# A change to a kernel

A Trainium2 kernel in raw Bass. Each change is traced through the code before it is run; then its result is given, and at the end why.

## The inputs

From the reference program:

~~~python
D_MODEL = 1024
BATCH = 1
SEQ = 512
DEPTH = 1
HEAD_DIM = 64
N_ATTN_HEADS = 8
ATTN_WIDTH = N_ATTN_HEADS * HEAD_DIM
N_SGU_GROUPS = 8
SGU_GROUP_DIM = 64
SGU_WIDTH = N_SGU_GROUPS * SGU_GROUP_DIM
MIX_WIDTH = ATTN_WIDTH + SGU_WIDTH
IN_WIDTH = 3 * ATTN_WIDTH + 2 * SGU_WIDTH
DILATION_PATTERNS = ((128, 1), (512, 4), (2048, 16))
SGU_CHUNK = 128
ROPE_THETA = 500000.0
ROT_DIM = HEAD_DIM // 4
N_GROUPS = 4
EXPERTS_PER_GROUP = 8
TOP_K = 2
EXPERT_FF = 256
LN_EPS = 1e-5
NEG_INF = -1e30
DEEPNORM_ALPHA = (2 * DEPTH) ** 0.25
DEEPNORM_BETA = (8 * DEPTH) ** -0.25
DEPTH_2 = 2
GRID_W = 64
CTX_LEN = 256
N_EVEN = (DEPTH_2 + 1) // 2
N_ODD = DEPTH_2 // 2
EPS = 1e-6
ROPE_BASE = 10000.0
CHUNK = 128
Q_BLOCK = 128
RET_HEADS = 8
RET_DK = 64
RET_DV = 64
RET_WIDTH = RET_HEADS * RET_DV
SSD_HEADS = 8
SSD_HEADDIM = 64
SSD_INNER = SSD_HEADS * SSD_HEADDIM
SSD_GROUPS = 2
SSD_STATE = 128
SSD_CONV = 5
CONV_CH = SSD_INNER + 2 * SSD_GROUPS * SSD_STATE
MLA_HEADS = 16
def setup_inputs(seed=0):
    out = dict(first_inputs(seed))
    for name, value in second_inputs(seed + 1).items():
        if name != "x":
            out[name + "_2"] = value
    return out
def setup_inputs(seed=0):
    import zlib
    import numpy as np
    out = dict(_drawn_inputs(seed))
    spreads = {}
    factors = {'sgu_ln_b': 7.937,
     'b_group': 8.0,
     'b_expert': 8.0,
     'ssd_conv_b_2': 6.224,
     'ssd_d_2': 8.0,
     'ssd_norm_w_2': 8.0,
     'ret_gn_w_2': 8.0,
     'mla_q_norm_w_2': 8.0,
     'mla_kv_norm_w_2': 8.0,
     'final_norm_w_2': 2.79}
    for name, (base, spread) in spreads.items():
        noise = np.random.default_rng([zlib.crc32(name.encode()), seed]).standard_normal(out[name].shape)
        drawn = base * np.exp(spread * noise) if base else spread * noise
        out[name] = jnp.asarray(drawn.astype(out[name].dtype))
    for name, factor in factors.items():
        out[name] = (out[name] * factor).astype(out[name].dtype)
    return out
~~~

## The kernel

This version passes the check below. Parts that the changes do not touch are left out, as marked.

~~~python
import numpy as np
import concourse.bass as bass
from concourse import mybir
P = 128
F32 = mybir.dt.float32
F32R = mybir.dt.float32r
I32 = mybir.dt.int32
U32 = mybir.dt.uint32
NTILE = 24
ALU = mybir.AluOpType
ACT = mybir.ActivationFunctionType
AX = mybir.AxisListType.X
S_, D = 512, 1024
# ... lines 14 to 19 left out
def constants():
# ... lines 21 to 34 left out
    v = dict(ident=np.eye(P), ones=np.ones((P, P)), U=le, L=le.T, SL=(i[:, None] > i[None, :]),
# ... lines 36 to 38 left out
             iot=np.tile(i, (P, 1)), tid=i[:, None] + P * np.arange(4)[None, :],
# ... lines 40 to 47 left out
FOLLOWS = dict(
# ... lines 49 to 67 left out
    token_ids=("selected", 1), conv_w=("wsp_m", 1), log_a=("conv_w", 1), cums_used=("log_a", 1), neg_cum=("cums_used", 1))
class Lane:
    def __init__(self, e, own):
        self.e, self.own, self.passed, self.raised, self.tally, self.last = e, own, {}, {}, {}, None
    def wait_ge(self, sig, value):
        if value > 0 and sig.base + value > self.passed.get(sig.sem.name, 0):
            self.e.wait_ge(sig.sem, sig.base + value)
            self.passed[sig.sem.name] = sig.base + value
    def settle(self):
        if self.last:
            self.wait_ge(*self.last)
    def up(self, ins, sig):
        sig = sig or self.own
        assert sig.before is None or self.raised[sig.before[0]] == sig.before[1]
        n = self.raised[sig.name] = self.raised.get(sig.name, 0) + 1
        self.last = (sig, n)
        return ins.then_inc(sig.sem, 1)
    def tt(self, dst, a, b, op, inc=None):
        return self.up(self.e.tensor_tensor(dst, a, b, op), inc)
    def ts(self, dst, a, s1, s2, op0, op1=None, inc=None):
        if op1 is None:
            return self.up(self.e.tensor_scalar(dst, a, s1, None, op0), inc)
        return self.up(self.e.tensor_scalar(dst, a, s1, s2, op0, op1), inc)
    def stt(self, dst, a, s, b, op0, op1, inc=None):
        return self.up(self.e.scalar_tensor_tensor(dst, a, s, b, op0, op1), inc)
    def red(self, dst, a, op, neg=False, inc=None):
        return self.up(self.e.tensor_reduce(dst, a, AX, op, negate=neg), inc)
    def recip(self, dst, a, inc=None):
        return self.up(self.e.reciprocal(dst, a), inc)
    def copy(self, dst, src, inc=None):
        return self.up(self.e.tensor_copy(dst, src), inc)
    def fn(self, dst, src, f, inc=None, **kw):
        return self.up(self.e.activation(dst, src, f, **kw), inc)
    def cast(self, dst, src, inc=None):
        return self.up(self.e.copy(dst, src), inc)
    def mul(self, dst, src, by, inc=None):
        return self.up(self.e.mul(dst, src, by), inc)
    def acc(self, out, pairs, inc=None):
        for k, (l, r) in enumerate(pairs):
            ins = self.e.matmul(out, l, r, start=k == 0, stop=k == len(pairs) - 1)
        if inc:
            self.up(ins, inc)
    def each(self, outs, inc=None):
        for o, l, r in outs:
            ins = self.e.matmul(o, l, r, start=True, stop=True)
        if inc:
            self.up(ins, inc)
    def turns(self, pairs, ident, inc):
        for o, i_ in pairs:
            ins = self.e.transpose(o, i_, ident[0:i_.shape[0], 0:i_.shape[0]])
        self.up(ins, inc)
class Chain:
    def __init__(self, lane):
        self.lane = lane
    def tt(self, *a, **k):
        self.lane.settle()
        return self.lane.tt(*a, **k)
    def ts(self, *a, **k):
        self.lane.settle()
        return self.lane.ts(*a, **k)
    def stt(self, *a, **k):
        self.lane.settle()
        return self.lane.stt(*a, **k)
    def red(self, *a, **k):
        self.lane.settle()
        return self.lane.red(*a, **k)
    def recip(self, *a, **k):
        self.lane.settle()
        return self.lane.recip(*a, **k)
    def copy(self, *a, **k):
        self.lane.settle()
        return self.lane.copy(*a, **k)
# ... lines 140 to 142 left out
class Signal:
    def __init__(self, name, sem, base, before=None):
        self.name, self.sem, self.base, self.before = name, sem, base, before
class Sems:
    def __init__(self, nc, follows):
        self.nc, self.follows, self.had = nc, follows, {}
    def __call__(self, name):
        if name not in self.had:
            if name in self.follows:
                before, total = self.follows[name]
                sig = self(before)
                self.had[name] = Signal(name, sig.sem, sig.base + total, (before, total))
            else:
                self.had[name] = Signal(name, self.nc.alloc_semaphore(f"s_{name}"), 0)
        return self.had[name]
def bc(ap, n):
    return ap.unsqueeze(2).to_broadcast([P, ap.shape[1], n])
# ... lines 160 to 166 left out
def program(nc, A, out):
    S = Sems(nc, FOLLOWS)
# ... lines 169 to 171 left out
    PS = nc.alloc_psum_tensor("PS", [P, 4096], F32)
    def bk(i, n=512, at_=0):
        return PS[:, 512 * i + at_:512 * i + at_ + n]
# ... lines 175 to 180 left out
    MIX, MIXr = at("MIX", E0 + 6144, 6144), at("MIXr", E0 + 6144, 6144, F32R)
# ... lines 182 to 191 left out
    C, o = {}, 0
    for n, w in CONST:
        C[n] = con[:, o:o + w]
        o += w
    ident, ones, iot = C["ident"], C["ones"], C["iot"]
# ... lines 197 to 204 left out
    U = []
    def piece(src, freed, hi=None):
        U.append(dict(src=src, k=src.shape[0] // P, n=src.shape[1], freed=freed, hi=hi, hi_free=None, ord=None))
# ... lines 208 to 298 left out
    def fetch(s, n, *after):
        u = U[n]
        if n >= 4:
            s.wait_ge(*U[n - 4]["freed"])
        for x in after:
            s.wait_ge(*x)
        s.e.dma_start(cut(u, u["raw"]), u["src"].rearrange("(k p) n -> p k n", p=P)).then_inc(S(f"piece{u['slot']}").sem, 16)
    def landed(x, n):
        x.wait_ge(S(f"piece{U[n]['slot']}"), U[n]["turn"])
# ... lines 308 to 320 left out
    def parts(p, n):
        p.wait_ge(S("low"), U[n]["ord"])
        return cut(U[n], U[n]["hi"]), cut(U[n], U[n]["low"])
    def ask(v):
        v.wait_ge(S("val"), v.raised[S("arg").name])
    def answer(a, dst, src, f, **kw):
        a.wait_ge(S("arg"), a.raised.get(S("val").name, 0) + 1)
        a.fn(dst, src, f, inc=S("val"), **kw)
    def count(x, name):
        return x.raised.get(S(name).name, 0)
    def rope(v, x, heads, width, r0, half, cs, sn, u, w, inc):
# ... lines 332 to 336 left out
        v.tt(uu, xr, cs.unsqueeze(1).unsqueeze(1).to_broadcast(shape), ALU.mult)
        v.tt(ww, xr, sn.unsqueeze(1).unsqueeze(1).to_broadcast(shape), ALU.mult)
        v.settle()
        v.tt(xr[:, :, 0, :], uu[:, :, 0, :], ww[:, :, 1, :], ALU.subtract)
        v.tt(xr[:, :, 1, :], uu[:, :, 1, :], ww[:, :, 0, :], ALU.add, inc=inc)
    def ln_dve(v, x, n, g, b, eps, scratch, inc):
# ... lines 343 to 349 left out
        c.ts(rs, mv[:, 1:2], eps, None, ALU.add, inc=S("arg"))
        ask(v)
        v.recip(rs, rs)
        c.ts(x, x, mv[:, 0:1], rs, ALU.subtract, ALU.mult)
        c.tt(x, x, g, ALU.mult)
        c.tt(x, x, b, ALU.add, inc=inc)
# ... lines 356 to 358 left out
    early = [[gate[:, :], AT[:, 4096:6144]], [R[:, 8192:10240], MIX[:, 0:2048]]]
# ... lines 360 to 373 left out
    def ada_pe(p, c):
        if c < 24:
            w, b, q = ada_weights(p, c), ada_bank(c // 12), c % 12
            p.wait_ge(S("bcol"), 1)
            for i in range(2):
                for j in range(4):
                    k = 2 * j + i
                    ins = p.e.matmul(PS[32 * j:32 * j + 32, 512 * b:512 * b + 512], cTv[:, k, 22 - 2 * q:54 - 2 * q], w[k // 4][:, k % 4, :],
                                     start=q == 0 and i == 0, stop=q == 11 and i == 1)
            p.up(ins, S("ada_row"))
        if c in (12, 24):
            p.wait_ge(S("ada_copy"), c // 12)
            p.each([(bk(ada_bank(c // 12 - 1), 24, 24 * b), arow[:, 128 * b:128 * b + 128], sel24[:, 0:24]) for b in range(4)], S("ada_T"))
    def ada_act(a, c):
        if c in (11, 23):
            a.wait_ge(S("ada_row"), c + 1)
            a.wait_ge(S("ada_T"), c // 12)
            a.cast(arow, bk(ada_bank(c // 12)), inc=S("ada_copy"))
    def ada_dve(v, c):
        if c in (12, 24):
            l = c // 12 - 1
            cut4 = lambda x: x.rearrange("p (c b) -> p c b", b=4)
            v.wait_ge(S("ada_T"), l + 1)
            for b in range(4):
                v.tt(adav[l].rearrange("p (c b) s -> p c b s", b=4)[:, :, b, :], bk(ada_bank(l), 24, 24 * b).rearrange("p (c s) -> p c s", s=2),
                     cut4(bcol[:, 48 * l:48 * l + 48])[:, :, b].unsqueeze(2).to_broadcast([P, 12, 2]), ALU.add)
            v.settle()
            for q in (8, 32):
                v.ts(adav[l][:, q:q + 8, :], adav[l][:, q:q + 8, :], 1.0, None, ALU.add, inc=S("ada_add") if q == 32 else None)
# ... lines 403 to 440 left out
        a.fn(cond, cond, ACT.Silu, inc=S("cond"))
# ... lines 442 to 444 left out
    def begin_dve(v):
# ... lines 446 to 448 left out
        v.red(sel24, ident.rearrange("p (j n) -> p n j", n=32), ALU.add)
        v.copy(cTv[:, :, 22:24], bk(0, 16).rearrange("p (s k) -> p k s", s=2))
        v.copy(bcol, bk(0, 96, 16), inc=S("bcol"))
        for k in range(8):
            v.wait_ge(S("x_high"), k + 1)
            v.tt(xL[:, k, :], bk((k + 1) % 8), xH[:, k, :].bitcast(F32), ALU.subtract, inc=S("x_low"))
    def angles_dve(v):
        two_pi = 2.0 * float(np.pi)
        c1 = 6.28125
        c2 = float(np.float32(np.floor((two_pi - c1) * 2.0 ** 19) / 2.0 ** 19))
        c3 = two_pi - c1 - c2
        magic, pi = 12582912.0, 3.1415925
        v.wait_ge(S("in1"), 96)
        c = Chain(v)
        c.copy(posf, posi)
        c.tt(ang.rearrange("p (t f) -> p t f", t=4), bc(posf, 8), C["invf"].unsqueeze(1).to_broadcast([P, 4, 8]), ALU.mult)
        c.ts(kk, ang, 1.0 / two_pi, None, ALU.mult)
        c.ts(kk, kk, magic, None, ALU.add)
        c.ts(kk, kk, magic, None, ALU.subtract)
        c.stt(rr, kk, -c1, ang, ALU.mult, ALU.add)
        c.stt(rr, kk, -c2, rr, ALU.mult, ALU.add)
        c.stt(rr, kk, -c3, rr, ALU.mult, ALU.add)
        c.ts(rr, rr, pi, -pi, ALU.min, ALU.max, inc=S("arg"))
        c.ts(kk, rr, float(np.pi / 2), None, ALU.is_gt)
        c.ts(kk, kk, -two_pi, float(np.pi / 2), ALU.mult, ALU.add)
        ask(v)
        c.tt(rr, rr, kk, ALU.add)
        c.ts(rr, rr, pi, -pi, ALU.min, ALU.max, inc=S("arg"))
        ask(v)
# ... lines 478 to 483 left out
    mix1 = MIX[:, 0:2048].rearrange("p (t d) -> p t d", t=4)
    LNS1 = X[:, 448:464]
    def proj3(p, n, t, bank, aH_, aL_, inc):
        wh, wl = parts(p, n)
        ts_ = slice(128 * t, 128 * t + 128)
        p.acc(bk(bank, 256), three([(aH_[:, k, ts_], aL_[:, k, ts_]) for k in range(8)],
                                   [(wh[:, k, :], wl[:, k, :]) for k in range(8)]), inc=inc)
    def proj1_pe(p):
# ... lines 492 to 501 left out
        for n in range(10):
            for t in range(4):
# ... lines 504 to 507 left out
                if n < 8 and t % 2:
                    ada_pe(p, g // 2)
# ... lines 510 to 522 left out
    def proj1_act(a):
        high(a, W_IN[0])
        for n in range(10):
# ... lines 526 to 530 left out
            for t in range(4):
                g = 4 * n + t
                if n < 8 and t % 2:
                    ada_act(a, g // 2)
# ... lines 535 to 537 left out
                src = bk(g % 4, 256)
                if n < 4:
                    a.fn(ut[:, t, 256 * (n - 2):256 * (n - 2) + 256], src, ACT.Gelu, inc=S("act1"))
                elif n < 8:
                    i = g - 16
                    a.wait_ge(S("qk_T"), i - 1)
                    a.cast(tmp[t % 2][:, 0:256], src, inc=S("act1"))
                    if i:
                        turned_act(a, i - 1)
                else:
                    a.fn(vst[:, t, 256 * (n - 8):256 * (n - 8) + 256], src, ACT.Gelu, inc=S("act1"))
# ... lines 549 to 557 left out
    def proj1_dve(v):
        low(v, W_IN[0])
        def gated(t):
# ... lines 561 to 563 left out
            v.tt(z.rearrange("p (g d) -> p g d", g=8), bk(6 + t % 2).rearrange("p (g d) -> p g d", g=8), bc(bsp, 64), ALU.add)
            v.settle()
            v.tt(mix1[:, t, :], z, ut[:, t, :], ALU.mult, inc=S("gated"))
        for n in range(10):
            if n < 9:
                low(v, W_IN[n + 1])
            if n == 0:
                angles_dve(v)
                v.tt(wsp, wsp, C["L"].unsqueeze(1).to_broadcast([P, 8, 128]), ALU.mult, inc=S("wsp_m"))
            for t in range(4):
                g = 4 * n + t
                if n < 8 and t % 2:
                    ada_dve(v, g // 2)
                if n < 2:
                    v.wait_ge(S("proj1"), g + 1)
                    v.copy(vt[:, t, 256 * n:256 * n + 256], bk(g % 4, 256), inc=S("v_copy"))
# ... lines 580 to 587 left out
            if n == 8:
                for h in range(2):
                    v.wait_ge(S("wsp_T"), h + 1)
                    v.copy(wspT[:, 4 * h:4 * h + 4, :], bk(6 + h).rearrange("p (g t) -> p g t", g=4), inc=S("wsp_copy"))
                v.wait_ge(S("wsp_T"), 3)
                v.copy(bsp, bk(6, 8), inc=S("wsp_copy"))
# ... lines 594 to 596 left out
    probT = [ut, MIX[:, 2048:4096].rearrange("p (t d) -> p t d", t=4)]
# ... lines 598 to 601 left out
    def attn1_pe(p):
# ... lines 603 to 606 left out
        p.wait_ge(S("ada_add"), 1)
        c = 16
        for n in range(35):
# ... lines 610 to 616 left out
            if n >= 3 and units1[n - 3][1] == 3 and units1[n - 3][0] % 2:
# ... lines 618 to 620 left out
                for b in range(4):
                    for e in range(2):
                        h = 2 * hp + e
                        ins = p.e.matmul(PS[64 * e:64 * e + 64, 512 * 5 + 128 * b:512 * 6], vt[:, b, 64 * h:64 * h + 64],
                                         probT[e][:, b, 128 * b:512], start=b == 0, stop=b == 3)
                p.up(ins, S("o"))
# ... lines 627 to 632 left out
            if n in ADA_AT:
                ada_pe(p, c)
                c += 1
    def attn1_dve(v):
        c = 16
        for n in range(35):
            if n < 32:
# ... lines 640 to 645 left out
                v.stt(x[:, 0:w], bk(n % 3, w), 0.125, lnc[:, t, 0:w], ALU.mult, ALU.add, inc=S("masked"))
                v.settle()
                v.red(m, x[:, 0:w], ALU.max, neg=True, inc=S("top"))
            if 1 <= n <= 32:
# ... lines 650 to 652 left out
                v.recip(l, l)
                v.settle()
                v.ts(x, x, l, None, ALU.mult, inc=S("prob"))
            if n in ADA_AT:
                ada_dve(v, c)
                c += 1
    def attn1_act(a):
        a.wait_ge(S("gated"), 4)
        c = 16
        for n in range(35):
# ... lines 663 to 678 left out
            if n in ADA_AT:
                ada_act(a, c)
# ... lines 681 to 684 left out
    hT = MIX[:, 2048:6144].rearrange("p (k t) -> p k t", k=8)
    lg = X[:, 5120:5264].rearrange("p (t n) -> p t n", t=4)
    def out1_sp(s):
# ... lines 688 to 690 left out
        for j, nm in enumerate(("ln1_g", "ln1_b", "ln2_g", "ln2_b")):
# ... lines 692 to 697 left out
    def out1_pe(p):
# ... lines 699 to 704 left out
        def logits(t):
# ... lines 706 to 710 left out
            p.wait_ge(S("h1_T_copy"), 2 * t + 2)
            p.wait_ge(S("logit"), t)
            p.wait_ge(S("in3"), 176)
            p.acc(bk(3, 36), [(hT[:, k, 128 * t:128 * t + 128], wr[:, k, :]) for k in range(8)], inc=S("logit_m"))
        for c in range(2):
            w = [landed(p, W_O + 2 * c), landed(p, W_O + 2 * c + 1)]
            for t in range(4):
                g = 4 * c + t
                p.wait_ge(S("added1"), g - 2)
# ... lines 720 to 726 stand in the diff
            a.wait_ge(S("mix_T"), k + 1)
            a.cast(mT[:, 4 + k, :], bk((3, 5, 6)[k % 3]), inc=S("mix_T_copy"))
        def copies(t):
            for b in range(2):
                a.wait_ge(S("h1_T"), 2 * t + b + 1)
                a.cast(hT[:, 4 * b:4 * b + 4, 128 * t:128 * t + 128], bk(5 + b).rearrange("p (k t) -> p k t", k=4), inc=S("h1_T_copy"))
        for t in range(4):
# ... lines 734 to 740 stand in the diff
            v.wait_ge(S("logit_m"), t + 1)
            v.tt(lg[:, t, :], bk(3, 36), br, ALU.add, inc=S("logit"))
        v.wait_ge(S("in3"), 176)
        for c in range(2):
            for t in range(4):
                g = 4 * c + t
                hv = hl[:, t, 512 * c:512 * c + 512]
                v.wait_ge(S("out1"), g + 1)
                v.stt(hv, hv, ALPHA, bk(g % 3), ALU.mult, ALU.add, inc=S("added1"))
                if c:
# ... lines 751 to 757 stand in the diff
            g.wait_ge(S("h1"), t + 1)
            g.e.dma_start(h1d[128 * t:128 * t + 128, :], hl[:, t, :]).then_inc(S("h1_kept").sem, 16)
    wgu_all = A["w_gate_up"][0].rearrange("g e (k p) n -> (g e) p k n", p=P)
    wd_all = A["w_down"][0].rearrange("g e (k p) n -> (g e) p k n", p=P)
    NFIX, NMORE = 16, 15
    MORE_AT = NFIX
    eji = sm[:, 0:32].bitcast(I32)
    idx = sm[:, 224:272].bitcast(U32)
    tidx, didx = idx[:, 0:24], idx[:, 24:48]
# ... lines 767 to 796 stand in the diff
        v8 = lambda a: a.rearrange("p (t e) -> p t e", t=4)
        v4d = lambda a: a.rearrange("p (t g e) -> p t g e", t=4, g=4)
# ... lines 799 to 812 stand in the diff
        ohb = v4(oh).unsqueeze(3).to_broadcast([P, 4, 4, 8])
        c.tt(bv, el, ohb, ALU.mult)
        c.red(v8(es), big.rearrange("p (t g e) -> p t e g", t=4, g=4), ALU.add)
        m1, m2 = gm[:, 4:8], gm[:, 8:12]
        def first_of(dst, src, m):
            c.tt(v8(dst), v8(src), b4(m, 8), ALU.is_equal)
            c.tt(v8(kk8), v8(dst), C["rank8"].unsqueeze(1).to_broadcast([P, 4, 8]), ALU.mult)
            c.red(km[:, 4:8], v8(kk8), ALU.max)
            c.tt(v8(dst), v8(kk8), b4(km[:, 4:8], 8), ALU.is_equal)
        c.red(m1, v8(es), ALU.max)
        first_of(o1, es, m1)
# ... lines 824 to 896 stand in the diff
    XSLOT += [(X[:, 1024:3072], (S("h1"), 4))] + [(ring[:, a_:a_ + 2048], (S("ada_row"), 24)) for a_ in (4096, 6144, 0, 2048)]
    hg = [MIX[:, 4096:5120], MIX[:, 5120:6144], X[:, 0:1024]]
    yo = [MIX[:, 2048:3072], MIX[:, 3072:4096]]
    sil, ab, abT = ([MIX[:, a_ + 256 * j:a_ + 256 * j + 256] for j in range(2)] for a_ in (0, 512, 1024))
    aT = AT[:, :].rearrange("p (k t) -> p k t", k=8)
    hgT = [aT[:, :, 128 * j:128 * j + 128] for j in range(2)]
    hnb0 = [aT[:, :, 256 + 128 * j:384 + 128 * j] for j in range(2)]
    hnb6 = [MIX[:, 2688:3712], MIX[:, 1152:2176]]
    TILES = [x for i in range(8) for x in (2 * i, 2 * i + 1, MORE_AT + i)]
    at_tile = {n: j for j, n in enumerate(TILES)}
    def expert_slot(n, r):
        return XSLOT[6 * (n % 2) + r if n < MORE_AT else 12 + r % 2][0]
    def more_ready(n, third_):
        return S("w_more"), 32 * (3 * (n - MORE_AT) + third_ + 1)
# ... lines 911 to 915 left out
            s.wait_ge(S("up"), at_tile[n - 2] + 1)
# ... lines 917 to 922 left out
    def more_pieces(s, n, third_):
        if third_ == 1:
            s.wait_ge(S("up_half"), n - MORE_AT + 1)
        elif third_ == 2:
            s.wait_ge(S("up"), at_tile[n] + 1)
        elif n > MORE_AT:
            s.wait_ge(S("down"), 2 * at_tile[n - 1] + 2)
        else:
            s.wait_ge(*XSLOT[12][1])
            s.wait_ge(S("expert_ids"), 1)
        for e in range(2):
            o = 2 * (n - MORE_AT) + e
            if third_ == 0:
                MORE[o] = (s.e.value_load(eji[0:1, o:o + 1], min_val=0, max_val=31),
                           s.e.value_load(eji[0:1, 16 + o:17 + o], min_val=0, max_val=1))
# ... lines 938 to 942 left out
    def experts_sp(s):
        def some(n, rs):
            if n < MORE_AT:
# ... lines 946 to 949 left out
        for i in range(8):
            n = MORE_AT + i
# ... lines 952 to 956 left out
                s.wait_ge(S("up"), at_tile[14] + 1)
# ... lines 958 to 965 left out
    def experts_pool(g):
        g.wait_ge(S("logit"), 4)
        for x in hg:
            g.up(g.e.memset(x, 0.0), None)
        g.wait_ge(S("token_ids"), 1)
        g.settle()
        g.wait_ge(S("h1_kept"), 64)
        for j in range(NTILE + 5):
            if j < NTILE:
                n = TILES[j]
                g.wait_ge(S("rows_T"), 2 * (j - 2))
# ... lines 977 to 982 stand in the diff
                n = TILES[q]
                g.wait_ge(S("y_copy0"), q + 1)
                g.wait_ge(S("y_copy1"), q + 1)
                g.e.indirect_dma_start(yd, bass.IndirectOffsetOnAxis(didx[:, n:n + 1], 0), yo[q % 2], None,
                                       bounds_check=2 * S_ - 1, oob_is_err=False).then_inc(S(f"y_kept{q % 2}").sem, 16)
    def experts_pe(p):
        def rows(j):
            p.wait_ge(S(f"rows{j % 3}"), 16 * (j // 3 + 1))
# ... lines 991 to 995 left out
        def up(j, ks):
            n = TILES[j]
            for k in ks:
                for e in range(2):
                    w = expert_slot(n, 2 * (k // 4) + e).rearrange("p (k n) -> p k n", k=4)
                    ins = p.e.matmul(PS[64 * e:64 * e + 64, 512 * (2 + j % 2):512 * (3 + j % 2)],
                                     hgT[j % 2][:, k, 64 * e:64 * e + 64], w[:, k % 4, :], start=k == 0, stop=k == 7)
            p.up(ins, S("up" if ks[-1] == 7 else "up_half"))
        def down(j):
            n = TILES[j]
            p.wait_ge(S("hid_T_copy"), j + 1)
            p.wait_ge(*(more_ready(n, 2) if n >= MORE_AT else (S(f"w_down{n % 2}"), 32 * (n // 2 + 1))))
            w = [expert_slot(n, 4 + e).rearrange("p (k n) -> p k n", k=2) for e in range(2)]
            for c in range(2):
                p.wait_ge(S(f"y_copy{c}"), j)
                for f in range(2):
                    for e in range(2):
                        ins = p.e.matmul(PS[64 * e:64 * e + 64, 512 * (5 + c):512 * (6 + c)],
# ... lines 1014 to 1019 stand in the diff
            if j < NTILE:
                p.wait_ge(S("rowsA"), j + 1)
                p.wait_ge(S("rowsD"), j + 1)
                p.wait_ge(S("hidden"), j - 1)
                if n < MORE_AT:
                    p.wait_ge(S(f"w_up{n % 2}"), 64 * (n // 2 + 1))
                    up(j, range(8))
                else:
# ... lines 1028 to 1033 left out
            if n >= MORE_AT:
# ... lines 1035 to 1070 left out
    def experts_dve(v):
        def rows(j):
            v.wait_ge(S("rows_T"), 2 * j + 2)
            v.wait_ge(S("up"), j - 1)
            v.copy(hgT[j % 2][:, 4:8, :], bk(1).rearrange("p (k t) -> p k t", k=4), inc=S("rowsD"))
        rows(0)
        for j in range(NTILE + 1):
# ... lines 1078 to 1083 left out
            if j:
# ... lines 1085 to 1087 left out
                v.copy(yo[q % 2][:, 0:512], bk(5), inc=S("y_copy0"))
            if j < NTILE:
                v.wait_ge(S("hid_T"), j + 1)
                v.wait_ge(S("down"), 2 * (j - 1))
                v.copy(abT[j % 2], bk(4, 256), inc=S("hid_T_copy"))
# ... lines 1093 to 1104 left out
    def rstd_dve(v, t):
# ... lines 1106 to 1108 left out
        v.ts(ss[:, 6 + t:7 + t], ss[:, t:t + 1], 1.0 / D, EPS2, ALU.mult, ALU.add, inc=S("arg"))
        ask(v)
        v.recip(ss[:, 6 + t:7 + t], ss[:, 6 + t:7 + t])
# ... lines 1112 to 1115 left out
    def tail_pe(p, hn, b0, b1):
        n = count(p, "normed_T") // 2
        p.wait_ge(S("normed"), n + 1)
        for h, b in enumerate((b0, b1)):
# ... lines 1120 to 1125 left out
    def tail_dve(v, b0, dst, l, shift, scale, t, *after):
# ... lines 1127 to 1130 left out
        for j in range(4):
            v.ts(dst[:, j, :], bk(b0, 128, 128 * j), adav[l][:, 8 * scale + j, t // 4:t // 4 + 1],
                 adav[l][:, 8 * shift + j, t // 4:t // 4 + 1], ALU.mult, ALU.add, inc=S("tail_dve"))
    def tail_act(a, b1, dst, l, shift, scale, t, *after):
        n = count(a, "tail_act") // 4
        a.wait_ge(S("ada_add"), l + 1)
# ... lines 1137 to 1139 left out
        for j in range(4):
            k = 4 + j
            a.fn(dst[:, k, :], bk(b1, 128, 128 * j), ACT.Identity, inc=S("tail_act"),
                 scale=adav[l][:, 8 * scale + k, t // 4:t // 4 + 1], bias=adav[l][:, 8 * shift + k, t // 4:t // 4 + 1])
    cmb = [Z[:, a_:a_ + 1024] for Z, a_ in ((MIX, 4096), (MIX, 5120), (R, 9216), (R, 10240))]
# ... lines 1145 to 1149 left out
    cR = C["cosR"].rearrange("p (t f) -> p t f", t=4)
    sR = C["sinR"].rearrange("p (t f) -> p t f", t=4)
# ... lines 1152 to 1156 left out
    T6 = [i for i, (w, t) in enumerate(G6) if w != "v"]
    R6 = [i for i, (w, t) in enumerate(G6) if w != "v" and t < 4]
# ... lines 1159 to 1161 left out
    def qkv_pe(p):
        def project(i):
# ... lines 1164 to 1174 left out
            p.acc(bk(i % 4), [(aT[:, k, 128 * t:128 * t + 128], ws[k]) for k in range(8)], inc=S("proj6"))
# ... lines 1176 to 1200 left out
        for i in range(10, 18):
# ... lines 1202 to 1204 left out
            if i == 14:
                p.wait_ge(S("dt_w"), 1)
                for b, (t0, ln) in ((6, (0, 512)), (7, (512, 256))):
                    for r in range(2):
                        for j in range(4):
                            ins = p.e.matmul(PS[32 * j:32 * j + 32, 512 * b:512 * b + ln], dtw[:, 2 * j + r, :], aT[:, 2 * j + r, t0:t0 + ln],
                                             start=r == 0, stop=r == 1)
                    p.up(ins, S("dt_raw"))
# ... lines 1213 to 1220 left out
    def qkv_act(a):
        def copy(i):
            w, t = G6[i]
            a.wait_ge(S("proj6"), i + 1)
            if i == 0:
                a.wait_ge(S("down"), 2 * NTILE)
                a.wait_ge(S("normed_T"), 4)
            if w == "q":
                m = [j for j in T6 if G6[j][0] == "q" and G6[j][1] % 2 == t % 2 and j < i]
                if m:
                    a.wait_ge(S("qk6_T"), T6.index(m[-1]) + 1)
                a.cast(qtmp[t % 2], bk(i % 4), inc=S("proj6_copy"))
            elif w == "k":
                a.mul(rk[:, t, :], bk(i % 4), 0.125, inc=S("proj6_copy"))
            else:
                if t < 4:
                    a.wait_ge(S("combined"), 4)
                a.cast(rv[:, t, :], bk(i % 4), inc=S("proj6_copy"))
        def turned(i):
            m = T6.index(i)
            dst = (rqT, rkT)[G6[i][0] == "k"]
            t = G6[i][1]
            a.wait_ge(S("qk6_T"), m + 1)
            a.cast(dst[:, :, 128 * t:128 * t + 128], bk(4 + m % 2).rearrange("p (k t) -> p k t", k=4), inc=S("qk6_copy"))
# ... lines 1245 to 1252 left out
        copy(0)
        one(0)
        copy(1)
        turned(0)
        copy(2)
        one(1)
        copy(3)
# ... lines 1260 to 1262 left out
        copy(4)
        tail(1)
        turned(3)
        copy(5)
        one(3)
        tail(2)
        for i in range(6, 10):
            copy(i)
# ... lines 1271 to 1274 left out
        for i in range(10, 14):
            copy(i)
# ... lines 1277 to 1280 left out
        for i in range(14, 18):
            copy(i)
# ... lines 1283 to 1290 left out
    def qkv_dve(v):
        def one(t):
# ... lines 1293 to 1296 left out
            c.stt(hl[:, t, :], ca, w1c[:, t:t + 1], hl[:, t, :], ALU.mult, ALU.add)
            c.stt(hl[:, t, :], cb, w2c[:, t:t + 1], hl[:, t, :], ALU.mult, ALU.add, inc=S("combined"))
# ... lines 1299 to 1311 left out
        v.red(sel32, ident.rearrange("p (j n) -> p n j", n=32), ALU.add, inc=S("sel32"))
# ... lines 1313 to 1322 left out
    dtw = MIX[:, 3712:3968].rearrange("p (k n) -> p k n", k=8)
# ... lines 1324 to 1327 left out
    cw = MIX[0:6, 0:1024]
# ... lines 1329 to 1332 left out
    def qkv_pool(g):
        for t in range(4):
# ... lines 1335 to 1339 left out
            for s_ in range(2):
                g.e.dma_start(cmb[2 * (t % 2) + s_], yd[S_ * s_ + 128 * t:S_ * s_ + 128 * t + 128, :]).then_inc(S(f"gathered{t}").sem, 16)
        g.up(g.e.memset(MIX[:, 3712:3968], 0.0), None)
        g.wait_ge(S("h2"), 4)
        for dst, src in ((dl, row(A["ret_decay_logit_2"][0].rearrange("a h -> (a h)"), 16)),
# ... lines 1345 to 1349 left out
            g.e.dma_start(dst, src).then_inc(S("params").sem, 16)
        g.settle()
        g.copy(dtw[:, :, 0:16], landed(g, DT), inc=S("dt_w"))
# ... lines 1353 to 1358 left out
    def softplus_dve(v, x, n, u, w, lw, z):
        c = Chain(v)
        c.ts(u, x, -1.0, None, ALU.mult)
        c.tt(u, x, u, ALU.min, inc=S("arg"))
        ask(v)
        c.ts(w, u, 1.0, None, ALU.add, inc=S("arg"))
        ask(v)
        c.ts(w, w, 1.0, None, ALU.subtract)
        c.ts(z, w, 0.0, None, ALU.is_equal)
        c.tt(w, w, z, ALU.add)
        c.tt(lw, lw, z, ALU.add)
        c.recip(w, w)
# ... lines 1371 to 1377 left out
    def decay_dve(v):
# ... lines 1379 to 1383 left out
        c.ts(CU[:, 0:8], la[:, 0:8], C["jp1"], None, ALU.mult)
        c.ts(CU[:, 8:16], la[:, 8:16], C["rj"], None, ALU.mult)
        c.ts(ET, la, 128.0, None, ALU.mult)
        c.tt(WW, ET, CU, ALU.subtract, inc=S("arg"))
        ask(v)
        c.ts(sA, la, -1.0, None, ALU.mult)
        v.wait_ge(S("proj6"), 10)
        for h in range(8):
            c.ts(td, C["dm"], la[:, h:h + 1], None, ALU.mult)
            c.stt(Dr[:, h, :], C["dm"], sA[:, 8 + h:9 + h], td, ALU.mult, ALU.min, inc=S("arg") if h == 7 else None)
        ask(v)
    def dt_dve(v):
        v.wait_ge(S("dt_sel"), 1)
        v.tt(dt, bk(6, 96).rearrange("p (t n) -> p t n", t=6), dtb.unsqueeze(1).to_broadcast([P, 6, 16]), ALU.add)
        softplus_dve(v, fl(dt), 96, X[:, 5632:5728], X[:, 5728:5824], sm[:, 32:128], sm[:, 128:224])
        v.wait_ge(S("conv_w_T"), 1)
        v.copy(X[:, 4256:4304], bk(6, 48, 256), inc=S("conv_w"))
    def decay_act(a):
        softplus_act(a, sA, sB, sm[:, 0:16])
        n = count(a, "val")
        a.wait_ge(S("arg"), n + 1)
        a.fn(WW, WW, ACT.Exp)
        a.fn(ET, ET, ACT.Exp)
        a.fn(CU, CU, ACT.Exp, inc=S("val"))
        answer(a, X[:, 1024:2048], X[:, 1024:2048], ACT.Exp)
    mx = MIX[:, :].rearrange("p (t d) -> p t d", t=6)
# ... lines 1410 to 1637 left out
    def conv_act(a):
        a.wait_ge(S("params"), 128)
        a.fn(ea, alog, ACT.Exp, inc=S("exp_a"))
# ... lines 1641 to 1647 left out
        for b in range(8):
            if b % 2 == 0:
                high(a, RET + 3 + b // 2)
            if b == 2:
                a.wait_ge(S("arg"), count(a, "val") + 1)
# ... lines 1653 to 1665 left out
    def conv_dve(v):
# ... lines 1667 to 1673 left out
        for b in range(8):
# ... lines 1675 to 1687 left out
            for t0, ln, at_ in SEG:
                dst = cv[b % 2][:, t0:t0 + ln]
# ... lines 1690 to 1795 left out
    def gates_vec(x, l, m, both, scratch):
        x.wait_ge(S("ada_add"), l + 1)
# ... lines 1798 to 2111 left out
    def latent_pe(p):
# ... lines 2113 to 2146 left out
        for b, (t0, ln) in ((2, (0, 512)), (3, (512, 256))):
            for r in range(2):
                for j in range(4):
                    ins = p.e.matmul(PS[32 * j:32 * j + 32, 512 * b:512 * b + ln], w[:, 2 * j + r, :], aT1[:, 2 * j + r, t0:t0 + ln],
# ... lines 2151 to 2236 left out
    def heads_pe(p, hf):
# ... lines 2238 to 2280 left out
        for n in range(35):
# ... lines 2282 to 2288 left out
            if n >= 3 and units2[n - 3][1] == 3:
# ... lines 2290 to 2293 left out
                for b in range(6):
                    for e in range(2):
                        ins = p.e.matmul(PS[64 * e:64 * e + 64, 512 * 6:512 * 6 + 256], vm[:, b, 64 * h:64 * h + 64],
# ... lines 2297 to 2305 left out
    def heads_act(a, hf):
# ... lines 2307 to 2330 left out
        for n in range(35):
# ... lines 2332 to 2338 left out
            if n >= 3 and units2[n - 3][1] == 3:
                h = units2[n - 3][0]
                r0, hh = 64 * (h % 2), 8 * hf + h
                a.wait_ge(S("o2"), hh + 1)
                for e in range(2):
                    a.cast(oT[r0:r0 + 64, hh // 2, 256 * e:256 * e + 256], PS[64 * e:64 * e + 64, 512 * 6:512 * 6 + 256], inc=S("o2_copy"))
            if 2 <= n < 34:
# ... lines 2346 to 2348 left out
                a.wait_ge(S("o2"), 8 * hf + units2[n - 2][0])
                a.cast(pTm[0][:, :, 128 * t:128 * t + 128], bk(4, 384).rearrange("p (b q) -> p b q", b=3), inc=S("pT_act"))
    def heads_dve(v, hf):
# ... lines 2352 to 2374 left out
        for n in range(35):
# ... lines 2376 to 2388 left out
            if 2 <= n < 34:
# ... lines 2390 to 2392 left out
                v.wait_ge(S("o2"), 8 * hf + units2[n - 2][0])
# ... lines 2394 to 2535 left out
~~~

## The check

Each version is built for the chip and then run in the instruction-level simulator with its race detector on. The run must end, and the outputs must be finite and agree with the reference within bounds. A version can fail by a data race, a semaphore race, a deadlock, NaN or inf, wrong values, a read of memory that it has not written, or a refusal by the build. The simulator fills memory that was never written with NaN and refuses most reads of bytes that still belong to an earlier tile. The race detector takes semaphore waits and drains, with what follows from them, as order. Queue order serves between TensorE's matmuls and transposes, except in the row-tile case below; on another engine it does not order a compute instruction's write after an earlier compute instruction's read, whatever the distance. It also counts as data races, when nothing orders them, two engines on one PSUM bank and 32-partition quadrant, reads included; two matmuls from different row tiles of one tiling mode into one bank and quadrant; and two Pool instructions in which different Q7 cores both read or both write the same 16 partitions, the cores being counted from each operand's start partition. A wait on an engine's compute instruction covers its earlier compute instructions. Most reads of SBUF or PSUM bytes last written under another tensor's name are refused, padding included.

## Change 1, to the kernel above

~~~diff
--- before.py
+++ after.py
@@ -720,7 +720,6 @@
                 p.acc(bk(g % 3), [(mT[:, k, 128 * t:128 * t + 128], w[k // 4][:, k % 4, :]) for k in range(8)], inc=S("out1"))
                 if c and t:
                     logits(t - 1)
-        ada_pe(p, 20)
         logits(3)
     def out1_act(a):
         for k in range(4):
@@ -734,7 +733,6 @@
             ln_act(a, LNS1)
             if t:
                 copies(t - 1)
-        ada_act(a, 20)
         copies(3)
     def out1_dve(v):
         def logit(t):
@@ -751,7 +749,6 @@
                     ln_dve(v, hl[:, t, :], 1024, lnr[:, 0:1024], lnr[:, 1024:2048], EPS1, LNS1, S("h1"))
                     if t:
                         logit(t - 1)
-        ada_dve(v, 20)
         logit(3)
     def out1_pool(g):
         for t in range(4):
@@ -767,30 +764,33 @@
     rt0 = X[:, 5264:6144]
     gm, ge, oh, ky, km, ps = (rt0[:, 16 * j:16 * j + 16] for j in range(6))
     w1c, w2c, dd = km[:, 8:12], km[:, 12:16], gm[:, 12:16]
-    A1, A2, AS, RK, JJ, PP = (MIX[:, 128 * j:128 * j + 128] for j in range(6))
+    A1, A2, AS = (MIX[:, 128 * j:128 * j + 128] for j in range(3))
+    AS5 = MIX[:, 256:416]
+    ASE, MW, PP = (MIX[:, 128 * j + 32:128 * j + 160] for j in range(3, 6))
     v32 = lambda a: a.rearrange("p (t n) -> p t n", t=4)
+    at_row = MIX[:, 960:1984].rearrange("p (n i) -> p n i", n=8)
+    of_tile = rt0[:, 448:832].rearrange("p (n j c) -> p n j c", n=8, j=2)
     sel = [(MIX[:, 960 + 128 * n:1088 + 128 * n], rt0[:, 448 + 48 * n:496 + 48 * n]) for n in range(8)]
     def route_pe(p):
-        for c in (21,):
+        for c in (20, 21):
             ada_pe(p, c)
         p.wait_ge(S("chosen"), 1)
+        tile = lambda q, n: v32(AS)[:, q, :].unsqueeze(1).to_broadcast([P, n, 32])
+        p.e.matmul(bk(0, 160), C["U"], AS5, start=True, stop=False)
         for q in range(4):
-            p.acc(bk(0, 32, 32 * q), [(ones, v32(AS)[:, r, :]) for r in range(q)] + [(C["U"], v32(AS)[:, q, :])])
-        p.acc(bk(0, 32, 128), [(ones, v32(AS)[:, r, :]) for r in range(4)], inc=S("ranks"))
-        for c in (22, 23, 24):
+            ins = p.e.matmul(bk(0, 160).rearrange("p (t n) -> p t n", t=5)[:, q + 1:5, :], ones, tile(q, 4 - q),
+                             start=False, stop=q == 3)
+        p.up(ins, S("ranks"))
+        for c in (22, 23):
             ada_pe(p, c)
         p.wait_ge(S("selected"), 1)
         p.acc(bk(1, 48), sel, inc=S("row_ids"))
+        ada_pe(p, 24)
     def route_act(a):
-        for c in (21,):
-            ada_act(a, c)
+        ada_act(a, 23)
         answer(a, ge, ge, ACT.Exp)
         answer(a, dd, dd, ACT.Exp)
-        for c in (22, 23, 24):
-            ada_act(a, c)
     def route_dve(v):
-        for c in (21,):
-            ada_dve(v, c)
         gl = lg[:, :, 0:4]
         el = lg[:, :, 4:36].rearrange("p t (g e) -> p t g e", g=4)
         v4 = lambda a: a.rearrange("p (t g) -> p t g", t=4)
@@ -799,14 +799,10 @@
         b4 = lambda a, n: a.unsqueeze(2).to_broadcast([P, 4, n])
         c = Chain(v)
         c.red(gm[:, 0:4], gl, ALU.max)
-        c.tt(v4(ge), gl, b4(gm[:, 0:4], 4), ALU.subtract, inc=S("arg"))
         c.tt(v4(oh), gl, b4(gm[:, 0:4], 4), ALU.is_equal)
         c.tt(v4(ky), v4(oh), C["rank4"].unsqueeze(1).to_broadcast([P, 4, 4]), ALU.mult)
         c.red(km[:, 0:4], v4(ky), ALU.max)
         c.tt(v4(oh), v4(ky), b4(km[:, 0:4], 4), ALU.is_equal)
-        ask(v)
-        v.red(ps[:, 0:4], v4(ge), ALU.add)
-        c.recip(ps[:, 0:4], ps[:, 0:4])
         es, e1, o1, o2, kk8, e2 = (rt0[:, 96 + 32 * j:128 + 32 * j] for j in range(6))
         big = rt0[:, 320:448]
         bv = big.rearrange("p (t g e) -> p t g e", t=4, g=4)
@@ -824,73 +820,68 @@
         c.stt(e2, o1, -3e38, es, ALU.mult, ALU.add)
         c.red(m2, v8(e2), ALU.max)
         first_of(o2, e2, m2)
+        v.wait_ge(S("logit_m"), 4)
+        v.up(v.e.memset(AS5[:, 128:160], 0.0), None)
+        c.tt(v4d(A1), ohb, v8(o1).unsqueeze(2).to_broadcast([P, 4, 4, 8]), ALU.mult)
+        c.tt(v4d(A2), ohb, v8(o2).unsqueeze(2).to_broadcast([P, 4, 4, 8]), ALU.mult)
+        c.tt(AS, A1, A2, ALU.add, inc=S("chosen"))
+        pad = [MIX[:, 800 + 48 * j:848 + 48 * j] for j in range(2)]
+        less, place = MIX[:, 1984:2000], MIX[:, 2000:2032]
+        for x in pad:
+            v.up(v.e.memset(x[:, 0:16], 0.0), None)
+        c.ts(place, iot[:, 0:32], -1.0, 2.0 * MORE_AT - 1.0, ALU.mult, ALU.add)
+        c.stt(v32(ASE), iot[:, 0:32].unsqueeze(1).to_broadcast([P, 4, 32]), -64.0, v32(AS), ALU.mult, ALU.add)
+        for j in range(4):
+            c.ts(less[:, 4 * j:4 * j + 4], C["tid"], 4096.0 - (S_ if j == 3 else 0.0), None, ALU.subtract)
+        magic = 12582912.0
+        tl = pad[0][:, 16:48]
+        v.wait_ge(S("ranks"), 1)
+        c.ts(tl, bk(0, 32, 128), 32.5, 1.0 / 64, ALU.subtract, ALU.mult)
+        c.ts(tl, tl, magic, None, ALU.add)
+        c.ts(tl, tl, magic, 0.0, ALU.subtract, ALU.max)
+        for j, sh in enumerate((1, 2, 4, 8, 16)):
+            src, dst = pad[j % 2], pad[1 - j % 2]
+            c.tt(dst[:, 16:48], src[:, 16:48], src[:, 16 - sh:48 - sh], ALU.add)
+        incl, before = pad[1][:, 16:48], pad[1][:, 15:47]
+        c.tt(place, place, before, ALU.add)
+        c.ts(MW, bk(0, 128), 64.0, 64.0, ALU.is_gt, ALU.mult)
+        c.tt(v32(MW), v32(MW), place.unsqueeze(1).to_broadcast([P, 4, 32]), ALU.mult)
+        c.tt(PP, bk(0, 128), ASE, ALU.subtract)
+        c.tt(PP, PP, MW, ALU.add)
+        both = MIX[:, 2624:2880].rearrange("p (s n) -> p s n", s=2)
+        pos, jc, pc = MIX[:, 928:936], MIX[:, 936:944], MIX[:, 944:952]
+        c.tt(both, MIX[:, 0:256].rearrange("p (s n) -> p s n", s=2), PP.unsqueeze(1).to_broadcast([P, 2, 128]), ALU.mult)
+        c.red(pos, MIX[:, 2624:2880].rearrange("p (n e) -> p n e", e=32), ALU.add)
+        c.ts(jc, pos, 1.0 / 128, -0.498, ALU.mult, ALU.add)
+        c.ts(jc, jc, magic, None, ALU.add)
+        c.ts(jc, jc, magic, None, ALU.subtract)
+        c.stt(pc, jc, -128.0, pos, ALU.mult, ALU.add)
+        c.tt(of_tile[:, :, 0, :], iot[:, 0:24].unsqueeze(1).to_broadcast([P, 8, 24]), bc(jc, 24), ALU.is_equal)
+        v.tt(at_row, iot.unsqueeze(1).to_broadcast([P, 8, P]), bc(pc, P), ALU.is_equal)
+        v.settle()
+        v.tt(of_tile[:, :, 1, :], of_tile[:, :, 0, :], bc(less[:, 8:16], 24), ALU.mult)
+        c.tt(of_tile[:, :, 0, :], of_tile[:, :, 0, :], bc(less[:, 0:8], 24), ALU.mult, inc=S("selected"))
+        cmpv = MIX[:, 2048:2560].rearrange("p (j e) -> p j e", e=32)
+        ejf, is_ = MIX[:, 2560:2576], MIX[:, 2576:2592]
+        v.tt(cmpv, incl.unsqueeze(1).to_broadcast([P, 16, 32]), bc(iot[:, 0:16], 32), ALU.is_le)
+        c.red(ejf, cmpv, ALU.add)
+        c.ts(is_, ejf, 32.0, None, ALU.is_lt)
+        c.copy(eji[:, 16:32], is_)
+        c.ts(ejf, ejf, 31.0, None, ALU.min)
+        c.copy(eji[:, 0:16], ejf, inc=S("expert_ids"))
+        v.wait_ge(S("row_ids"), 1)
+        v.ts(idx, bk(1, 48), 4096.0, None, ALU.add, inc=S("token_ids"))
+        ada_dve(v, 24)
+        c.tt(v4(ge), gl, b4(gm[:, 0:4], 4), ALU.subtract, inc=S("arg"))
+        ask(v)
+        c.red(ps[:, 0:4], v4(ge), ALU.add)
+        c.recip(ps[:, 0:4], ps[:, 0:4])
         c.tt(dd, m2, m1, ALU.subtract, inc=S("arg"))
         ask(v)
         c.ts(w1c, dd, 1.0, None, ALU.add)
         c.recip(w1c, w1c)
         c.tt(w1c, w1c, ps[:, 0:4], ALU.mult)
         c.tt(w2c, w1c, dd, ALU.mult)
-        v.wait_ge(S("logit_m"), 4)
-        c.tt(v4d(A1), ohb, v8(o1).unsqueeze(2).to_broadcast([P, 4, 4, 8]), ALU.mult)
-        c.tt(v4d(A2), ohb, v8(o2).unsqueeze(2).to_broadcast([P, 4, 4, 8]), ALU.mult)
-        c.tt(AS, A1, A2, ALU.add, inc=S("chosen"))
-        cnt, tl, pa, pb_, bs_ = (MIX[:, 768 + 32 * j:800 + 32 * j] for j in range(5))
-        v.wait_ge(S("ranks"), 1)
-        c.tt(RK, bk(0, 128), AS, ALU.subtract)
-        c.copy(cnt, bk(0, 32, 128))
-        c.ts(tl, cnt, 64.0, None, ALU.is_gt)
-        for m in range(128, 512, 64):
-            c.stt(tl, cnt, float(m), tl, ALU.is_gt, ALU.add)
-        c.copy(pa, tl)
-        src, dst = pa, pb_
-        for sh in (1, 2, 4, 8, 16):
-            c.copy(dst[:, 0:sh], src[:, 0:sh])
-            c.tt(dst[:, sh:32], src[:, sh:32], src[:, 0:32 - sh], ALU.add)
-            src, dst = dst, src
-        incl = src
-        cmpv = MIX[:, 960:960 + 512].rearrange("p (j e) -> p j e", e=32)
-        ejf = MIX[:, 1984:2000]
-        c.tt(cmpv, incl.unsqueeze(1).to_broadcast([P, 16, 32]), bc(iot[:, 0:16], 32), ALU.is_le)
-        c.red(ejf, cmpv, ALU.add)
-        c.ts(MIX[:, 2000:2016], ejf, 32.0, None, ALU.is_lt)
-        c.copy(eji[:, 16:32], MIX[:, 2000:2016])
-        c.ts(ejf, ejf, 31.0, None, ALU.min)
-        c.copy(eji[:, 0:16], ejf, inc=S("expert_ids"))
-        c.tt(bs_, incl, tl, ALU.subtract)
-        c.stt(bs_, iot[:, 0:32], -1.0, bs_, ALU.mult, ALU.add)
-        c.ts(bs_, bs_, 2.0 * MORE_AT - 1.0, None, ALU.add)
-        c.ts(JJ, RK, 64.0, None, ALU.is_ge)
-        for m in range(128, 512, 64):
-            c.stt(JJ, RK, float(m), JJ, ALU.is_ge, ALU.add)
-        c.stt(PP, JJ, -64.0, RK, ALU.mult, ALU.add)
-        c.ts(RK, JJ, 0.0, None, ALU.is_gt)
-        c.tt(v32(JJ), v32(JJ), bs_.unsqueeze(1).to_broadcast([P, 4, 32]), ALU.add)
-        c.tt(JJ, JJ, RK, ALU.mult)
-        c.tt(v32(JJ), v32(JJ), iot[:, 0:32].unsqueeze(1).to_broadcast([P, 4, 32]), ALU.add)
-        c.stt(PP, JJ, 64.0, PP, ALU.mult, ALU.add)
-        pos, jc, pc = MIX[:, 928:936], MIX[:, 936:944], MIX[:, 944:952]
-        for s_, Aq in ((0, A1), (1, A2)):
-            c.tt(JJ, Aq, PP, ALU.mult)
-            c.red(pos[:, 4 * s_:4 * s_ + 4], v32(JJ), ALU.add)
-        magic = 12582912.0
-        c.ts(jc, pos, 1.0 / 128, -0.498, ALU.mult, ALU.add)
-        c.ts(jc, jc, magic, None, ALU.add)
-        c.ts(jc, jc, magic, None, ALU.subtract)
-        c.stt(pc, jc, -128.0, pos, ALU.mult, ALU.add)
-        less = MIX[:, 2016:2024]
-        c.ts(less[:, 0:4], C["tid"], 4096.0, None, ALU.subtract)
-        c.ts(less[:, 4:8], C["tid"], 4096.0 - S_, None, ALU.subtract)
-        v.settle()
-        for n in range(8):
-            s_, q = n // 4, n % 4
-            v.ts(sel[n][0], iot, pc[:, n:n + 1], None, ALU.is_equal)
-            v.ts(sel[n][1][:, 0:24], iot[:, 0:24], jc[:, n:n + 1], less[:, q:q + 1], ALU.is_equal, ALU.mult)
-            v.ts(sel[n][1][:, 24:48], iot[:, 0:24], jc[:, n:n + 1], less[:, n:n + 1], ALU.is_equal, ALU.mult,
-                 inc=S("selected") if n == 7 else None)
-        for c_ in (22, 23, 24):
-            ada_dve(v, c_)
-        v.wait_ge(S("row_ids"), 1)
-        v.ts(idx, bk(1, 48), 4096.0, None, ALU.add, inc=S("token_ids"))
     XSLOT = [(HIw[:, 0:2048], (S("proj1"), 40)), (HIw[:, 2048:4096], (S("proj1"), 40)), (gate[:, :], (S("ada_row"), 16)),
              (R[:, 8192:10240], (S("spatial"), 4))]
     XSLOT += [(R[:, a_:a_ + 2048], (S("o"), 4)) for a_ in (0, 2048, 4096, 6144, 10240)]
@@ -977,6 +968,7 @@
                 g.e.indirect_dma_start(hg[j % 3], None, h1d, bass.IndirectOffsetOnAxis(tidx[:, n:n + 1], 0),
                                        bounds_check=S_ - 1, oob_is_err=False).then_inc(S(f"rows{j % 3}").sem, 16)
             if j == 0:
+                g.wait_ge(S("ada_add"), 2)
                 g.e.dma_start(ht[:, 4:6, :], A["ctx_2"][0].rearrange("(t p) d -> p t d", p=P)).then_inc(S("ctx").sem, 16)
             if j >= 5:
                 q = j - 5
@@ -1014,6 +1006,7 @@
                                          abT[j % 2][:, 128 * f + 64 * e:128 * f + 64 * e + 64], w[e][:, f, 512 * c:512 * c + 512],
                                          start=f == 0, stop=f == 1)
                 p.up(ins, S("down"))
+        p.wait_ge(S("ada_add"), 2)
         rows(0)
         for j in range(NTILE + 1):
             n = TILES[j] if j < NTILE else 0
~~~

### Trace

1. The hunks in order.
- out1: the calls for c=20 leave `out1_pe`, `out1_act` and `out1_dve`.
- Scratch names: `AS5` is MIX 256:416, `ASE` 416:544, `MW` 544:672, `PP` 672:800. `at_row` and `of_tile` are views over the bytes of `sel`.
- `route_pe`: chunks 20 and 21 first. Ranks become one 160-column matmul plus four accumulating ones in bank 0. Chunk 24 moves behind `row_ids`.
- `route_act`: only `ada_act(a, 23)`, then the two Exps.
- `route_dve`: softmax work moves to the end, rank arithmetic is rewritten, `selected` precedes `expert_ids`, and `ada_dve(v, 24)` follows `token_ids`.
- Pool and PE gain `wait_ge(S("ada_add"), 2)`.

2. Do the removed calls lose work? `ada_act` acts only for `c in (11, 23)` and `ada_dve` only for `c in (12, 24)`. The removed ACT and DVE calls at 20, 21, 22, DVE 23 and ACT 24 were therefore empty. PE still runs 20, 21, 22, 23, 24 in order, so `start=q == 0` and `stop=q == 11` stay paired. `ada_row` still reaches 24.

3. Can the new order deadlock? PE runs 20 and 21, waits `chosen`, raises `ranks`, runs 22 and 23, and waits `selected`. ACT waits `ada_row` 24 and `ada_T` 1, then raises `ada_copy` to 2. DVE needs only `ranks` to raise `selected`, then `expert_ids`, then waits `row_ids`. PE raises `row_ids`, enters `ada_pe(p, 24)`, passes `ada_copy` 2 and raises `ada_T` 2. DVE passes `ada_T` 2, raises `ada_add` 2, then asks for both Exps, and ACT is free by then. PE passes its new wait. Pool needs `token_ids` and then `ada_add` 2, neither of which depends on Pool's gather. The loop is open. The ada weight fetches are in omitted lines; the delayed chunk 20 comes after `logits(3)`, whose `in3` wait was already met by `logits(0)`.

4. Do the rank matmuls compute the old sums? The first writes `U·AS_t` for blocks 0..3 and `U·0` for block 4, with `start=True` over all 160 columns. At q=0 the output is blocks 1..4 and the moving operand is `AS_0` repeated four times; at q=1, blocks 2..4, three copies; at q=3, block 4, one copy. Block t gets the sum of `ones·AS_r` for r<t, and block 4 the full count, as before. The only clear is the first matmul's, so the later ones add, as the Trainium skill's PSUM page states. 160 fp32 columns fit in one bank. The repeat is a free-dimension step of zero; partitions still come from dim 0.

5. Are `AS5` bytes written first? MIX 384:416 comes from the memset after `logit_m` 4, and 256:384 from `c.tt(AS, ...)`. That raises `chosen` after settling on all earlier work. PE waits `chosen`. Closed.

6. Do the new MIX ranges hit live data? `hT` is MIX 2048:6144, and cmpv (2048:2560), ejf/is_ (2560:2592) and `both` (2624:2880) lie in it. DVE has passed `v.wait_ge(S("logit_m"), 4)`, after the last matmul that reads hT. Among the scratch: pads 800:896, pos/jc/pc 928:952, at_row 960:1984, less 1984:2000, place 2000:2032; no two overlap. Later `yo[0]` is 2048:3072, part of it written by ACT. That needs `down`, which follows PE's `ada_add` 2 wait and hence these DVE instructions. `sil`, `ab`, `abT` follow the same way. Pool's memsets of hg touch MIX 4096:6144 and X 0:1024, away from this scratch.

7. Is the prefix sum right? Each pad has zeros in 0:16. Pass 0 reads pad[0] into pad[1]; pass 4, shift 16, reads pad[0][0:32] and writes pad[1]. So `incl` is pad[1][16:48], and `before` = pad[1][15:47] starts with a memset zero. Both pads' data columns are written before being read. The two memsets are disjoint, and the next `c.ts` settles on the second, covering the first.

8. Does the rounded tile count agree? (cnt−32.5)/64 gives −0.508 at 0, clipped to 0; 0.492 at 64, giving 0; 0.508 at 65, giving 1; 1.492 at 128, giving 1; 7.492 at 512, giving 7. The old comparisons give the same.

9. Does `PP` match? For a chosen expert e with exclusive rank r, PSUM holds r+1. The old value is r+64e when r<64, otherwise r+64(31−e+before)+64e, since the −64·JJ and +64·JJ cancel. New: `ASE` is −64e+1, so PP starts as r+64e. `MW` is 64 exactly when r+1>64, times place = 31−e+before. Equal. Non-chosen entries are multiplied by zero in `both`. The reduction gives eight columns, A1's four then A2's, as before.

10. Are the one-hot rows the same? at_row n compares iot with pc[n]. of_tile n has 24 columns for j=0, then 24 for j=1, matching 448+48n. `less` columns are tid−4096 for blocks 0, 1, 2 and tid−3584 for block 3. The first half uses 0:8, the second 8:16, hence S_ is added only for n≥4 in the second half. The j=1 product settles on the comparisons, and the in-place j=0 product settles on the j=1 product, so the overwrite is ordered after the read. `selected` is raised there, after at_row too.

11. Unsettled `v.tt` places: at_row reads pc, whose producer was settled by the of_tile comparison. The cmpv comparison reads `incl`, settled long before. Each output is disjoint from its neighbour's. `c.red` settles before reading cmpv. Closed.

12. PSUM banks. Bank 0 ranks: DVE's `out1` reads precede `chosen`. Bank 1 row_ids: likewise. Which bank is `ada_bank(1)`? The definition is left out, but its sum stays open across out1, which uses 0, 1, 2, 3, 5 and 6, so it is 4 or 7. ACT's cast there happens while PE can only write bank 1; chunk 24 writes it after `ada_copy` 2. DVE reads it after `ada_T` 2, and PE then stops at `ada_add` 2 before `rows(0)`. That same wait covers DVE's reads of banks 0 and 1.

13. Does late chunk 24 expose other buffers? Formerly it ended before `row_ids`, so `token_ids` implied it was over. Now Pool could load `ht[:, 4:6]` while ada buffers are still read, if they overlap; the placement is omitted, but `g.wait_ge(S("ada_add"), 2)` orders it. Slots fetched on `ada_row` 24 were not ordered behind `ada_T` before either.

14. Late softmax. gl is X 5120:5264, and gm, ge, dd, ps lie in rt0 0:96; of_tile covers rt0 448:832, so nothing clobbers them. The only X ranges the expert stage fills are 0:1024 and 1024:3072. The `arg` and `val` pairs stay ge then dd, and each `ask` precedes the read. w1c and w2c are finished before `experts_dve`.

15. Shared semaphores. `token_ids=("selected", 1)` still holds: DVE raises `selected` once first, so Pool needs one more than PE. `expert_ids` now falls after `selected`. Whether an omitted FOLLOWS line ties `selected` to `expert_ids` is not visible; if it did, `up` would stop the build. The printed lines show no such tie.

16. Weighing: no fault is met. The riskiest new access is DVE's late read of the ada bank and of bank 1 with the expert rows about to follow; `p.wait_ge(S("ada_add"), 2)` before `rows(0)` closes it. What remains is the unseen FOLLOWS entries and the broadcast moving operand. The forecast is a pass.

Verdict before the run: it passes the check (chance of passing: 82 in 100).

### Result

The version passed the check. It also gave the right result on a Trainium2 chip.

## Why change 1 passed

A near version failed with a data race:

~~~text
RaceCondition: Single-core race (core 0)
WRITE(H_49) without proper synchronization with prior op READ(H_49) which is PE instruction #1569, but this WRITE is only synchronized with PE instructions through #1565. The current op is SDMA packets on SWDGE queue 0 (qPoolDynamic) engines 0,1,2,3,4,5,6,7,8,9,10,11,12,13,14,15 (#5 on engine 0).
Prior Instruction I-1905 :  PE Matmult out=[dt.float32@PS_set+2120:[[4096, 128], [1, 24]]] in=[dt.float32@H_49_set+5168:[[6144, 128], [1, 24]], dt.float32@H_49_set+4608:[[6144, 128], [1, 128]]] start_tensor_calc=True stop_tensor_calc=True tile_size=(128, 128) tile_position=(0, 0)  update:S[s_ada_T]++1
[cut]
~~~

From that version to this one:

~~~diff
--- before.py
+++ after.py
@@ -969,4 +969,5 @@
                                        bounds_check=S_ - 1, oob_is_err=False).then_inc(S(f"rows{j % 3}").sem, 16)
             if j == 0:
+                g.wait_ge(S("ada_add"), 2)
                 g.e.dma_start(ht[:, 4:6, :], A["ctx_2"][0].rearrange("(t p) d -> p t d", p=P)).then_inc(S("ctx").sem, 16)
             if j >= 5:
~~~

The dangerous spot is `ada_pe(p, 24)`, which this change moves behind `row_ids`. In the kernel before it, chunk 24 ran ahead of `inc=S("row_ids")`. DVE waited for `row_ids` before raising `token_ids`, so Pool's wait for `token_ids` also covered the reads of `arow` and `sel24`.

After the move, `token_ids` covers PE only through the `row_ids` group. Without a further wait, Pool may issue the `ctx_2` load into `ht[:, 4:6, :]` while chunk 24 still reads.

The near version's message shows this. PE #1569 reads H_49 at 5168 and 4608 and raises `s_ada_T`, while the DMA's write is ordered only through #1565. The gap of four matches the four matmuls of `for b in range(4)`. With rows of 6144, columns 4096:6144 hold both offsets; that `ht` is a view of H_49 is likely, its definition being left out.

`g.wait_ge(S("ada_add"), 2)` restores the order: DVE raises that signal the second time only after `v.wait_ge(S("ada_T"), l + 1)` with l=1. The rule is the checker's: a write needs semaphore waits or drains, with what follows from them, to order it behind another engine's earlier read of the same bytes. The Trainium skill likewise says the engines synchronize only through semaphores.

The trace in hindsight. The forecast was right. Step 13 decided it: chunk 24 used to end before `row_ids`, and the Pool wait replaces the order that was lost. Step 13 left the overlap of `ht[:, 4:6]` with the ada buffers conditional on left-out lines; the near version's message, together with the one-line repair, bears it out, with `ht` as a view of H_49 still inferred. Step 12's "4 or 7" is settled as bank 4, since 2120 = 4·512 + 72. Step 15's doubt about the unseen FOLLOWS lines, and step 16's about the broadcast moving operand, are settled by the pass, the latter on the chip too. Step 16 named the PSUM reads before `rows(0)` as the riskiest access, while the near run points at Pool's load; no run without the PE wait is shown. Step 6's ACT writer of `yo[0]` rests on left-out lines.

To carry over. When an engine's work is moved behind the signal that a later DMA waits on, list the buffers the moved work still reads and check that the DMA overwriting them waits on a signal raised after those reads.
